# A change to a kernel

A Trainium2 kernel in raw Bass. Each change is traced through the code before it is run; then its result is given, and at the end why.

## The inputs

From the reference program:

~~~python
D_MODEL = 1024
BATCH = 1
SEQ = 1024
DEPTH = 1
DEC_BATCH = 8
DEC_SEQ = 1
PAST_LEN = 2048
PAGE_SIZE = 128
HEAD_DIM = 64
N_Q_HEADS = 8
N_KV_HEADS = 2
GQA_GROUP = N_Q_HEADS // N_KV_HEADS
WINDOW = 128
ROT_DIM = HEAD_DIM // 4
ROPE_THETA = 500000.0
N_HGRN_HEADS = 8
HGRN_DK = 64
HGRN_DV = 64
HGRN_CHUNK = 64
D_ATTN = N_Q_HEADS * HEAD_DIM
D_KV = N_KV_HEADS * HEAD_DIM
D_HGRN_K = N_HGRN_HEADS * HGRN_DK
D_HGRN = N_HGRN_HEADS * HGRN_DV
D_MIX = D_ATTN + D_HGRN
IN_SPLITS = (D_ATTN, D_KV, D_KV, D_HGRN_K, D_HGRN_K, D_HGRN, D_HGRN)
IN_COLS = sum(IN_SPLITS)
D_FF = 2816
EPS = 1e-6
NEG_INF = -1e30
kernel_name = "hymba_swa_sink_hgrn2_macaron_step"
_drawn_inputs = setup_inputs
def setup_inputs(seed: int = 0) -> dict:
    key = jax.random.key(seed)
    ks = jax.random.split(key, 24)
    f32 = jnp.float32
    def w(k, shape, fan_in):
        return jax.random.normal(k, shape, f32) * fan_in ** -0.5
    def gain(k, shape):
        return 1.0 + 0.05 * jax.random.normal(k, shape, f32)
    win_keep = min(WINDOW, PAST_LEN)
    return {
        "x_prompt": jax.random.normal(ks[0], (BATCH, SEQ, D_MODEL), f32),
        "x_sample": jax.random.normal(ks[1], (DEC_BATCH, DEC_SEQ, D_MODEL), f32),
        "cache_win_k": jax.random.normal(ks[2], (DEPTH, DEC_BATCH, win_keep, N_KV_HEADS, HEAD_DIM), f32),
        "cache_win_v": jax.random.normal(ks[3], (DEPTH, DEC_BATCH, win_keep, N_KV_HEADS, HEAD_DIM), f32),
        "state_hgrn": 0.3 * jax.random.normal(ks[4], (DEPTH, DEC_BATCH, N_HGRN_HEADS, HGRN_DK, HGRN_DV), f32),
        "ffn1_pre_g": gain(ks[5], (DEPTH, D_MODEL)),
        "ffn1_post_g": gain(ks[6], (DEPTH, D_MODEL)),
        "ffn1_w_gu": w(ks[7], (DEPTH, D_MODEL, 2 * D_FF), D_MODEL),
        "ffn1_w_down": w(ks[8], (DEPTH, D_FF, D_MODEL), D_FF),
        "mix_pre_g": gain(ks[9], (DEPTH, D_MODEL)),
        "mix_post_g": gain(ks[10], (DEPTH, D_MODEL)),
        "w_in": w(ks[11], (DEPTH, D_MODEL, IN_COLS), D_MODEL),
        "attn_sinks": 0.5 * jax.random.normal(ks[12], (DEPTH, N_Q_HEADS), f32),
        "hgrn_lb": 0.1 * jax.random.normal(ks[13], (DEPTH + 1, D_HGRN_K), f32),
        "hgrn_out_g": gain(ks[14], (DEPTH, HGRN_DV)),
        "w_out": w(ks[15], (DEPTH, D_MIX, D_MODEL), D_MIX),
        "ffn2_pre_g": gain(ks[16], (DEPTH, D_MODEL)),
        "ffn2_post_g": gain(ks[17], (DEPTH, D_MODEL)),
        "ffn2_w_gu": w(ks[18], (DEPTH, D_MODEL, 2 * D_FF), D_MODEL),
        "ffn2_w_down": w(ks[19], (DEPTH, D_FF, D_MODEL), D_FF),
    }
def setup_inputs(seed=0):
    import zlib
    import numpy as np
    out = dict(_drawn_inputs(seed))
    spreads = {}
    factors = {'attn_sinks': 8.0, 'ffn2_post_g': 3.614}
    for name, (base, spread) in spreads.items():
        noise = np.random.default_rng([zlib.crc32(name.encode()), seed]).standard_normal(out[name].shape)
        drawn = base * np.exp(spread * noise) if base else spread * noise
        out[name] = __import__('jax').numpy.asarray(drawn.astype(out[name].dtype))
    for name, factor in factors.items():
        out[name] = (out[name] * factor).astype(out[name].dtype)
    return out
~~~

## The kernel

This version passes the check below. Parts that the changes do not touch are left out, as marked.

~~~python
from contextlib import ExitStack
import numpy as np
import concourse.bass as bass
from concourse import mybir
F32 = mybir.dt.float32
F32R = mybir.dt.float32r
U32 = mybir.dt.uint32
BF16 = mybir.dt.bfloat16
ALU = mybir.AluOpType
ACT = mybir.ActivationFunctionType
AX_X = mybir.AxisListType.X
P = 128
D_MODEL, D_FF = 1024, 2816
N_PROMPT, N_SAMPLE, PAST_LEN = 1024, 8, 2048
TOK = N_PROMPT + N_SAMPLE
NG = 3
GW = TOK // NG
KT = D_MODEL // P
HT = D_FF // P
HEAD, N_HEADS, N_KV, GQA = 64, 8, 2, 4
WINDOW, ROT, THETA = 128, 16, 500000.0
EPS, NEG = 1e-6, -2.0 ** 100
CH = 128
# ... lines 24 to 29 left out
FFN_STEPS = HT // 2
FFN_GRANULES, FFN_UNITS = 6, 4 * NG + NG * KT
G_IN = FFN_STEPS * FFN_GRANULES
# ... lines 33 to 38 left out
UNIT_CREDIT, EVAC_CREDIT, READY_CREDIT = FFN_UNITS, NG, 3
# ... lines 40 to 44 left out
V_GAIN = {"ffn1_pre": 0, "ffn1_post": 8, "mix_pre": 16, "mix_post": 24, "ffn2_pre": 32, "ffn2_post": 40}
PRE = {-1: V_GAIN["ffn1_pre"], 0: V_GAIN["mix_pre"], 1: V_GAIN["ffn2_pre"]}
# ... lines 47 to 61 left out
def build(nc, ins, outs):
    ctx = ExitStack()
    with ctx:
# ... lines 65 to 77 left out
        vecs = put("vecs", [P, NV], F32)
        half_gain = put("half_gain", [P, 2, KT], F32)
        lb = put("lb", [P, 3, TPH], F32)
        ident = put("ident", [P, P], F32)
        ones = put("ones", [P, P], F32)
        eps = put("eps", [P, 1], F32)
        head_ones = put("head_ones", [P, P], F32)
        rms = put("rms", [P, NG, GW], F32)
        raw = [put(f"raw{s}", [P, 1024], F32) for s in range(2)]
        w_hi = [put(f"w_hi{s}", [P, 1024], F32R) for s in range(2)]
        w_lo = [put(f"w_lo{s}", [P, 1024], F32R) for s in range(2)]
        x_at = at[0]
        x_hi = put("x_hi", [P, NG, KT, GW], F32R)
        x_lo = put("x_lo", [P, NG, KT, GW], F32R)
        x_end = zone = at[0]
        y = put("y", [P, NG, KT, GW], F32)
        resid = put("resid", [P, NG, KT, GW], F32)
        h_at = at[0]
        h = put("h", [P, NG, 4, GW], F32R)
        sq_bufs = [put("sq_a", [P, KT, GW], F32), put("sq_b", [P, KT, GW], F32, h_at + 4 * GW * 4)]
# ... lines 98 to 113 left out
        A = put("A", [P, N_HEADS, CH], F32)
        v_at = at[0]
        V = put("V", [P, N_CH, P], F32)
# ... lines 117 to 131 left out
        Q = put("Q", [P, TPH, TOK], F32)
# ... lines 133 to 136 left out
        F, KG, HI, v_raw, HG = (FK[:, 0], FK[:, 3]), (FK[:, 1], FK[:, 4]), FK[:, 2], FK[:, 4], FK[:, 0:4]
# ... lines 138 to 165 left out
        PS = ctx.enter_context(nc.psum_tensor("PS", [P, 8, 512], F32))
        raw_full = [sem(f"raw_full{s}") for s in range(3)]
        for n in ("consts_in w_gained w_hi_done w_ready unit_done unit_evac x_split_lo x_split_hi x_new y_scaled "
                  "sq_done ss_done sq_folded y_folded root_done rms_done spilled gain_done ones_done y_zero silu_done "
                  "h_ready mixc_in rope_in smp_in out_in win_out sig_done fmax_done ln_done rot_done rot_read roped vtp_done "
                  "vtok_done scan_done vt_done vc_done gend_done a_done kd_done divided "
                  "band_done dif0 dif1 dif2 dif3 dif4 dif5 dec0 dec1 dec2 dec3 dec4 dec5 dec6 dec7 qk0 qk1 qk2 qk3 qk4 qk7 "
                  "lvl0 lvl1 lvl2 lvl3 lvl4 "
                  "kdt_done kdtc_done o_done oc_done s_done st_done mem_zero sc_done es_ready es_done "
                  "exp_done rd_done pt_done ptc_done att_done attc_done csq_done css_done croot_done "
# ... lines 176 to 182 stand in the diff
        norms = [("S", 0, g) for g in range(NG)]
        norms += [("F", 0, g) for g in range(NG)] + [("S", 1, g) for g in range(NG)]
        norms += [("F", 1, 0), ("F", 1, 1), ("S", 2, 0), ("F", 1, 2), ("S", 2, 1), ("S", 2, 2)]
# ... lines 186 to 201 stand in the diff
            def store_stream(b, to, then=lambda g: None):
                for g in range(NG):
                    then(g)
                    sp.wait_ge(S["x_new"], NG * b + g + 1)
                    sp.dma_start(to[g], resid[:, g]).then_inc(S["spilled"], 16)
            def ffn1_step(i, first):
                for o in range(2 if first else 0, 4):
# ... lines 209 to 218 stand in the diff
            load(G_IN, 0, ins["w_in"][0])
            load(G_IN + 1, 1, ins["w_in"][1])
            load(G_IN + 2, 0, ins["w_in"][2])
            store_stream(0, outs["x1"], lambda g: load(G_IN + 3, 1, ins["w_in"][3]) if g == 1 else None)
            sp.wait_ge(S["rms_done"], norm_no[("S", 1, NG - 1)] + 1)
            sp.dma_start(rope_c[:], ins["rope"][0]).then_inc(S["rope_in"], 16)
            sp.dma_start(rope_s[:], ins["rope"][1]).then_inc(S["rope_in"], 16)
            sp.dma_start(rot[:], ins["rot"]).then_inc(S["rope_in"], 16)
            sp.dma_start(mixc[:], ins["mixc"]).then_inc(S["mixc_in"], 16)
            sp.dma_start(band[:], ins["band"]).then_inc(S["mixc_in"], 16)
            for n in range(4, EARLY + 2):
                load(G_IN + n, n % 2, ins["w_in"][n])
# ... lines 231 to 234 left out
            for n in range(EARLY + 2, IN_TILES):
                load(G_IN + n, n % 2, ins["w_in"][n])
            for o in range(2):
                load(G_OUT + o, o, ins["w_out"][o])
            def load_out(k, after=2):
                sp.wait_ge(S["w_ready"], G_OUT + k + after)
                sp.dma_start((o_raw if k % 3 == 2 and k < 2 * KT else raw[k % 3])[:], ins["w_out"][k % KT]).then_inc(raw_full[k % 3], 16)
            load_out(3, 1)
            sp.wait_ge(S["unit_done"], UNIT_CREDIT + U_OUT)
            sp.dma_start(state_s[:], ins["state"]).then_inc(S["smp_in"], 16)
            sp.dma_start(k_win_s[:], ins["k_cache"]).then_inc(S["smp_in"], 16)
            sp.dma_start(v_win_s[:], ins["v_cache"]).then_inc(S["smp_in"], 16)
            load_out(4, 1)
            sp.wait_ge(S["o_done"], BODIES)
            sp.dma_start(o_raw[:], ins["w_out"][2]).then_inc(raw_full[2], 16)
# ... lines 250 to 302 left out
        def _(pe):
            pe.sem_inc(S["unit_done"], UNIT_CREDIT)
            def unit(bank, u, pairs):
                pe.wait_ge(S["unit_evac"], u + 1)
                last = len(pairs) - 1
                for k, (w, v) in enumerate(pairs):
# ... lines 309 to 311 left out
                    mm = nc.tensor.matmul(PS[:, bank, :GW], wl, vh, start=False, stop=(k == last))
# ... lines 313 to 331 left out
            def norm_sum(n):
# ... lines 333 to 337 left out
                else:
                    pe.wait_ge(S["sq_done"], i + 1)
                tiles = KT // 2 if n in fold_no or n in y_fold_no else KT
                if i >= 2:
                    pe.wait_ge(S["root_done"], i - 1)
                for m in range(tiles):
                    mm = nc.tensor.matmul(PS[:, 3 + i % 2, :GW], ones[:], sq_bufs[sq_no[n]][:, m, :],
                                          start=(m == 0), stop=(m == tiles - 1))
                mm.then_inc(S["ss_done"], 1)
            def border_units(b, n, u):
                def ready(g):
                    if b >= 0 and g == 0:
                        norm_sum(("F", b, 1))
                        norm_sum(("F", b, 2))
                    pe.wait_ge(S["x_split_lo"], NG * (b + 1) + g + 1)
                pair_by_group(n, u, ready, lambda g: norm_sum(("S", b + 1, g)))
            def down(g, i, u, step_h, tiles=range(KT)):
                pe.wait_ge(S["h_lo_done"], step_h + NG + g + 1)
                for m in tiles:
                    unit((g * KT + m) % 3, u + 12 + g * KT + m,
                         [((w_hi[1 + t][:, m * P:(m + 1) * P], w_lo[1 + t][:, m * P:(m + 1) * P]),
                           (h[:, g, 2 * t, :], h[:, g, 2 * t + 1, :])) for t in range(2)])
            def ffn(n0, u0, f, b):
                def step(i, first, last):
                    u, step_h = u0 + 36 * i, 6 * FFN_STEPS * f + 6 * i
                    for o in range(2 if first else 0, 4):
                        project(n0 + 6 * i + o, o % 3, u + 3 * o)
                    pe.wait_ge(S["w_ready"], READY_CREDIT + n0 + 6 * i + 6)
                    for g in range(NG - 1 if last else NG):
                        down(g, i, u, step_h)
                    if last:
                        down(NG - 1, i, u, step_h, range(KT // 2))
                        norm_sum(("F", b, 0))
                        down(NG - 1, i, u, step_h, range(KT // 2, KT))
                step(0, True, False)
# ... lines 373 to 381 stand in the diff
                s, u = n % 2, U_IN + 3 * n
                pe.wait_ge(S["w_ready"], READY_CREDIT + G_IN + n + 1)
                for g in range(NG):
                    unit(g, u + g, [((w_hi[s][:, k * P:(k + 1) * P], w_lo[s][:, k * P:(k + 1) * P]),
                                     (x_hi[:, g, k, :], x_lo[:, g, k, :])) for k in range(KT)])
                    if g in hooks:
                        hooks[g]()
            def rotate(r):
                src = Q[:, r - 1] if r else KR
                if r == 0:
                    pe.wait_ge(S["rope_in"], 48)
                    pe.wait_ge(S["root_done"], norm_no[("S", 1, NG - 1)] + 1)
                for g in range(NG):
                    evacs = 3 * (T_Q + r - 1) + g + 1 if r else 2 * g + 1
                    pe.wait_ge(S["unit_evac"], EVAC_CREDIT + U_IN + evacs)
# ... lines 397 to 400 left out
            def values_by_token():
                pe.wait_ge(S["unit_evac"], EVAC_CREDIT + U_IN + 6)
                for j in range(N_CH):
                    mm = nc.tensor.transpose(PS[:, 6 + j // 4, (j % 4) * P:(j % 4 + 1) * P], v_raw[:, j * CH:(j + 1) * CH], ident[:])
                mm.then_inc(S["vtp_done"], 1)
# ... lines 406 to 410 left out
            def half_unit(v, part):
                n, g, bank, s = tile_of(v)
# ... lines 413 to 417 left out
                for k in range(part * KT // 2, (part + 1) * KT // 2):
                    wh, wl = w_hi[s][:, k * P:(k + 1) * P], w_lo[s][:, k * P:(k + 1) * P]
                    vh, vl = x_hi[:, g, k, :], x_lo[:, g, k, :]
                    nc.tensor.matmul(PS[:, bank, :GW], wh, vh, start=(k == 0), stop=False)
                    nc.tensor.matmul(PS[:, bank, :GW], wh, vl, start=False, stop=False)
                    mm = nc.tensor.matmul(PS[:, bank, :GW], wl, vh, start=False, stop=(k == KT - 1))
                if part == 1:
                    mm.then_inc(S["unit_done"], 1)
            def head_sums(n, j0, j1, bank):
                pe.wait_ge(S["csq_done"], n + 1)
                for j in range(j0, j1):
                    mm = nc.tensor.matmul(PS[:, bank + j - j0, :GW], head_ones[:], c_sq[:, j, :], start=True, stop=True)
                mm.then_inc(S["css_done"], 1)
            def body(i):
# ... lines 432 to 440 left out
                def level(l):
# ... lines 442 to 451 left out
                    for j in range(TPH):
                        for o in range(2):
# ... lines 454 to 460 left out
                            mm = nc.tensor.matmul(out, k, q, start=True, stop=True)
                    mm.then_inc(S[f"lvl{l}"], 1)
                def values():
# ... lines 464 to 469 left out
                    for j in range(N_CH):
                        mm = nc.tensor.transpose(PS[:, 6 + j // 4, (j % 4) * P:(j % 4 + 1) * P], HI[:, j * CH:(j + 1) * CH], ident[:])
# ... lines 472 to 483 left out
                def scores(h):
                    for j in range(2):
                        for n in range(2):
                            mm = nc.tensor.matmul(PS[:, 4 + n, j * w:(j + 1) * w], Q[half(n), 2 * h + j, c * CH:(c + 1) * CH],
                                                  KR[half(n), k0 * CH:(c + 1) * CH], start=False, stop=True, skip_group_check=True)
                    mm.then_inc(S["sc_done"], 1)
                def probs_by_key(h):
# ... lines 491 to 494 left out
                    for q in range(GQA):
                        for a in range(na):
                            at_ = (q % 2) * w + a * CH
                            mm = nc.tensor.transpose(PS[:, 4 + q // 2, at_:at_ + CH], sm[:, h, q * w + a * CH:q * w + (a + 1) * CH], ident[:])
                    mm.then_inc(S["pt_done"], 1)
                def attend(h):
# ... lines 501 to 506 left out
                    for a in range(na):
                        for n in range(2):
                            mm = nc.tensor.matmul(PS[half(n), 6, h * 2 * CH:(h + 1) * 2 * CH], v_tok[:, k0 + a, half(n)], pv[:, n, a],
                                                  start=(a == 0), stop=(a == na - 1))
                    mm.then_inc(S["att_done"], 1)
                def keys_by_token():
# ... lines 513 to 518 left out
                    for j in range(TPH):
                        mm = nc.tensor.transpose(PS[:, 7, j * P:(j + 1) * P], dd[:, 6, j, :], ident[:])
                    mm.then_inc(S["kdt_done"], 1)
                def states():
                    pe.wait_ge(S["kdtc_done"], i + 1)
                    pe.wait_ge(S["a_done"], 5 * i + 5)
                    for j in range(TPH):
                        for o in range(2):
                            mm = nc.tensor.matmul(PS[half(o), 2, j * HEAD:(j + 1) * HEAD], kdT[:, j * P + HEAD * o:j * P + HEAD * (o + 1)],
                                                  V[:, TPH * b + j, half(o)], start=True, stop=True)
                    mm.then_inc(S["s_done"], 1)
                def outputs():
# ... lines 531 to 536 left out
                    for j in range(TPH):
                        for o in range(2):
                            mm = nc.tensor.matmul(PS[half(o), 7, j * CH:(j + 1) * CH], V[:, TPH * b + j, half(o)], A[:, TPH * o + j, :],
# ... lines 540 to 579 left out
            def out_part(k, a):
# ... lines 581 to 588 left out
                hi, lo = (o_hi, o_lo) if k % 3 == 2 and k < 2 * KT else (w_hi[k % 3], w_lo[k % 3])
                for j in range(a * KT // 2, (a + 1) * KT // 2):
                    wh, wl, vh, vl = hi[:, j * P:(j + 1) * P], lo[:, j * P:(j + 1) * P], x_hi[:, g, j, :], x_lo[:, g, j, :]
                    nc.tensor.matmul(PS[:, k % 3, :GW], wh, vh, start=(j == 0), stop=False)
                    nc.tensor.matmul(PS[:, k % 3, :GW], wh, vl, start=False, stop=False)
                    mm = nc.tensor.matmul(PS[:, k % 3, :GW], wl, vh, start=False, stop=(j == KT - 1))
# ... lines 595 to 601 left out
            def sample_scores():
                pe.wait_ge(S["kcol_done"], 1)
                pe.wait_ge(S["croot_done"], 3)
                for b in range(N_SAMPLE):
                    for n in range(2):
                        mm = nc.tensor.matmul(PS[:, 4 + n, b * GQA:(b + 1) * GQA], k_win_s[half(n), b, :], Q[half(n), :, N_PROMPT + b],
                                              start=True, stop=True)
                mm.then_inc(S["s_scored"], 1)
            def sample_outputs(t):
# ... lines 611 to 615 left out
                for b in range(N_SAMPLE):
                    for o in range(2):
                        at_ = t * N_SAMPLE + b
                        mm = nc.tensor.matmul(PS[half(o), 6, at_:at_ + 1], state_s[half(o), t, b, :], qf[half(o), t, b:b + 1],
# ... lines 620 to 622 left out
            def sample_attend():
                pe.wait_ge(S["pTs_done"], 1)
                pe.wait_ge(S["vrow_in"], 16)
                for b in range(N_SAMPLE):
                    for n in range(2):
                        at_ = n * N_SAMPLE + b
                        mm = nc.tensor.matmul(PS[half(n), 3, :].rearrange("p (x j b) -> p x j b", x=16, b=N_SAMPLE)[:, 0, :, b],
# ... lines 630 to 679 left out
            def last_sum(part):
# ... lines 681 to 684 left out
                for m in range(2):
                    mm = nc.tensor.matmul(PS[:, 3 + i % 2, :GW], ones[:], sq_bufs[sq_no[("F", 1, 2)]][:, KT // 2 * part + m, :],
# ... lines 687 to 689 left out
            def pair_unit(g, o, halves=False):
                if g == 0:
                    pe.wait_ge(S["w_ready"], READY_CREDIT + G_FFN2 + o + 1)
                bank = (2 * g + o) % 3
                pe.wait_ge(S["unit_evac"], U_FFN2 + 2 * g + o + 1)
                for k in range(KT):
                    if halves and k % (KT // 2) == 0:
                        pe.wait_ge(S["x2_low"], 2 * k // KT + 1)
                    wh, wl, vh, vl = w_hi[o][:, k * P:(k + 1) * P], w_lo[o][:, k * P:(k + 1) * P], x_hi[:, g, k, :], x_lo[:, g, k, :]
                    nc.tensor.matmul(PS[:, bank, :GW], wh, vh, start=(k == 0), stop=False)
                    nc.tensor.matmul(PS[:, bank, :GW], wh, vl, start=False, stop=False)
                    mm = nc.tensor.matmul(PS[:, bank, :GW], wl, vh, start=False, stop=(k == KT - 1))
                mm.then_inc(S["unit_done"], 1)
            last_sum(0)
            pe.wait_ge(S["x_split_lo"], NG * 2 + 1)
# ... lines 705 to 708 left out
            pe.wait_ge(S["x_split_lo"], NG * 2 + 2)
# ... lines 710 to 714 left out
            ffn(G_FFN2, U_FFN2, 1, 2)
            for g in range(1, NG):
                norm_sum(("F", 2, g))
        @block.gpsimd
        def _(pool):
            nc.gpsimd.memset(ones[:], 1.0).then_inc(S["ones_done"], 1)
            nc.gpsimd.memset(eps[:], EPS).then_inc(S["ones_done"], 1)
            def border_pool(b):
                for g in range(NG):
                    n = ("S", b + 1, g)
# ... lines 725 to 731 stand in the diff
            pool.wait_ge(S["spilled"], 16 * NG)
            pool.wait_ge(S["sq_done"], norm_no[("S", 1, NG - 1)] + 1)
            pool.wait_ge(S["x_split_lo"], 2 * NG)
            nc.gpsimd.memset(St[:], 0.0).then_inc(S["mem_zero"], 1)
            def batch(ap, b):
                return ap[:, b * TPH * CH:(b + 1) * TPH * CH].rearrange("p (j c) -> p j c", j=TPH)
            def body(i):
# ... lines 739 to 743 left out
                nc.gpsimd.tensor_tensor(dd[:, 6], gb[:, :, CH - 1:CH].broadcast_to([P, TPH, CH]), gb,
                                        ALU.subtract).then_inc(S["dif5"], 1)
# ... lines 746 to 749 left out
            def low_attention(g):
                pool.wait_ge(S["cat_hi_a"], g + 1)
                nc.gpsimd.tensor_tensor(x_lo[:, g, 0:TPH], Q[:, :, g * GW:(g + 1) * GW],
                                        x_hi[:, g, 0:TPH].bitcast(F32), ALU.subtract).then_inc(S["cat_lo_a"], 1)
# ... lines 754 to 761 left out
            nc.gpsimd.tensor_tensor(state_s[:], state_s[:], kv_s[:], ALU.add).then_inc(S["snew_done"], 1)
            low_attention(2)
            pool.wait_ge(S["x_new"], 2 * NG)
            nc.gpsimd.memset(y[:], 0.0).then_inc(S["y_zero"], 1)
        @block.scalar
        def _(act):
            def split_hi(s, use, prior_unit):
                act.wait_ge(raw_full[s], 16 * use + 16)
                act.wait_ge(S["unit_done"], UNIT_CREDIT + prior_unit)
                nc.scalar.activation(w_hi[s][:], raw[s][:], ACT.Copy).then_inc(S["w_hi_done"], 1)
            def square(n, src):
                prior = [m for m in norms[:norm_no[n]] if sq_no[m] == sq_no[n]]
                if prior:
                    act.wait_ge(S["ss_done"], norm_no[prior[-1]] + 1)
                nc.scalar.activation(sq_bufs[sq_no[n]][:], src, ACT.Square, scale=D_MODEL ** -0.5).then_inc(S["sq_done"], 1)
            def inverse(n):
                i = norm_no[n]
                kind, b, g = n
                act.wait_ge(S["ss_done"], i + 1)
                if i >= 2:
                    act.wait_ge(S["rms_done"], i - 1)
                nc.scalar.activation(root[:, i % 2, :], PS[:, 3 + i % 2, :GW], ACT.Ln, bias=eps[:]).then_inc(S["root_done"], 1)
                act.wait_ge(S["root_done"], i + 1)
                if kind == "F" and g == 2:
                    act.wait_ge(S["x_new"], NG * b + 1)
                dst = rms[:, g, :] if kind == "S" else rms_y[:, g % 2, :]
                nc.scalar.activation(dst, root[:, i % 2, :], ACT.Exp, scale=-0.5).then_inc(S["rms_done"], 1)
            def gained_hi(b, g):
                for m in range(KT):
                    nc.scalar.activation(x_hi[:, g, m], resid[:, g, m], ACT.Copy, scale=vecs[:, PRE[b] + m:PRE[b] + m + 1])\
                        .then_inc(S["x_split_hi"], 1)
            def border_act(b, y_evac, first_pair):
                def square_y(g):
# ... lines 795 to 827 stand in the diff
                hi(2)
                square_x(2)
                inverse(("S", b + 1, 1))
                inverse(("S", b + 1, 2))
            def ffn(u0, f, slot_uses, b, next_pair):
                def silus(i, t, first):
                    for g in range(NG):
                        act.wait_ge(S["unit_evac"], EVAC_CREDIT + u0 + 36 * i + 6 * t + (2 * g if first and t == 0 else g) + 1)
                        nc.scalar.activation(silu_g[:, g], silu_g[:, g], ACT.Silu).then_inc(S["silu_done"], 1)
                def h_his(i, t):
                    for g in range(NG):
                        act.wait_ge(S["h_ready"], 6 * FFN_STEPS * f + 6 * i + 3 * t + g + 1)
                        if t == 0 and g == 0:
                            act.wait_ge(S["unit_done"], UNIT_CREDIT + u0 + 36 * i)
                        nc.scalar.activation(h[:, g, 2 * t, :], prod[:, g], ACT.Copy).then_inc(S["h_hi_done"], 1)
                def step(i, first, last):
                    u = u0 + 36 * i
                    use = lambda s, k: slot_uses[s] + 2 * i + k
                    if not first:
                        split_hi(1, use(1, 0), u)
                    if first:
                        if f == 0:
                            split_hi(2, use(2, 0), u)
                        silus(i, 0, first)
                    else:
                        silus(i, 0, first)
                        split_hi(2, use(2, 0), u)
                    if first:
                        split_hi(0, use(0, 1), u + 6)
                        h_his(i, 0)
                    else:
                        h_his(i, 0)
                        split_hi(0, use(0, 1), u + 3)
                    silus(i, 1, first)
                    split_hi(1, use(1, 1), u + 6)
                    split_hi(2, use(2, 1), u + 9)
                    h_his(i, 1)
                    if not last:
                        split_hi(0, use(0, 2), u + 12)
                step(0, True, False)
                with act.Fori(1, FFN_STEPS - 1) as i:
                    step(i, False, False)
                step(FFN_STEPS - 1, False, True)
# ... lines 871 to 886 stand in the diff
                split_hi(n % 2, 22 + n // 2, U_IN + prior)
            def batch(ap, b):
                return ap[:, b * TPH * CH:(b + 1) * TPH * CH].rearrange("p (j c) -> p j c", j=TPH)
            def first_decays(i):
                act.wait_ge(S["dif0"], i + 1)
                nc.scalar.activation(dd[:, 1], dd[:, 0], ACT.Exp, scale=-1.0).then_inc(S["dec1"], 1)
                act.wait_ge(S["dec1"], i + 1)
# ... lines 894 to 897 left out
            def sigmoid(t):
                act.wait_ge(S["unit_evac"], EVAC_CREDIT + U_IN + 3 * (T_F + 3 * t + 1))
# ... lines 900 to 903 left out
                nc.scalar.activation(F[t % 2], F[t % 2], ACT.Ln).then_inc(S["ln_done"], 1)
            for n in range(2, 4):
                in_split(n)
            act.wait_ge(S["vtp_done"], 1)
            act.wait_ge(S["mem_zero"], 1)
            nc.scalar.activation(v_tok[:].rearrange("p j c -> p (j c)"), PS[:, 6:8, :].rearrange("p a b -> p (a b)"),
                                 ACT.Copy).then_inc(S["vtok_done"], 1)
# ... lines 911 to 916 stand in the diff
            sigmoid(0)
            in_split(EARLY)
            logs(0)
            first_decays(0)
            decay(0, 1)
            decay(0, 2)
            in_split(EARLY + 1)
            gs = lambda r, g: r[:, :, g * GW:(g + 1) * GW]
            def head_squares(g):
# ... lines 926 to 928 left out
                nc.scalar.activation(c_sq[:], gs(HQ, g), ACT.Square, scale=HEAD ** -0.5).then_inc(S["csq_done"], 1)
            def head_log(g, j0, j1, bank):
                if g:
                    act.wait_ge(S["co_done"], g)
                nc.scalar.activation(c_root[:, j0:j1], PS[:, bank:bank + j1 - j0, :GW], ACT.Ln, bias=eps[:]).then_inc(S["croot_done"], 1)
            def head_exp(g, n):
                act.wait_ge(S["croot_done"], n)
                nc.scalar.activation(c_root[:], c_root[:], ACT.Exp, scale=-0.5).then_inc(S["crms_done"], 1)
            def hi_attention(g):
                act.wait_ge(S["attc_done"], BODIES if g else BODIES - 1)
                nc.scalar.activation(x_hi[:, g, 0:TPH], gs(Q, g), ACT.Copy).then_inc(S["cat_hi_a"], 1)
            def hi_hgrn(g):
                act.wait_ge(S["ch_done"], g + 1)
                nc.scalar.activation(x_hi[:, g, TPH:], gs(HQ, g), ACT.Copy).then_inc(S["cat_hi_h"], 1)
# ... lines 943 to 1045 left out
            def square_y(g):
                act.wait_ge(S["unit_evac"], EVAC_CREDIT + U_OUT + KT * (g + 1))
                square(("F", 1, g), y[:, g])
# ... lines 1049 to 1125 left out
            split_hi(0, 41, U_OUT + 22)
            split_hi(1, 41, U_OUT + 23)
            square_last(1)
            square_x(1)
            split_hi(2, 30, U_OUT + 24)
            inverse(("F", 1, 2))
            for a in range(2):
                if a:
                    act.wait_ge(S["x_new"], 2 * NG)
                else:
                    act.wait_ge(S["x2_half"], 1)
                for m in range(KT // 2 * a, KT // 2 * (a + 1)):
                    nc.scalar.activation(x_hi[:, 2, m], resid[:, 2, m], ACT.Copy, scale=vecs[:, PRE[1] + m:PRE[1] + m + 1])\
                        .then_inc(S["x2_hi"], 1)
            inverse(("S", 2, 1))
            square_x(2)
            inverse(("S", 2, 2))
            ffn(U_FFN2, 1, [41, 41, 30], 2, lambda: None)
        @block.vector
        def _(dve):
# ... lines 1146 to 1152 stand in the diff
            dve.wait_ge(S["gain_done"], 2)
            def split_lo(n, s):
                dve.wait_ge(S["w_hi_done"], n + 1)
                nc.vector.tensor_tensor(w_lo[s][:], raw[s][:], w_hi[s][:].bitcast(F32), ALU.subtract)\
                    .then_inc(S["w_ready"], 1)
            def fold(n):
                q = sq_bufs[sq_no[n]]
                dve.wait_ge(S["sq_done"], norm_no[n] + 1)
                nc.vector.tensor_tensor(q[:, 0:KT // 2], q[:, 0:KT // 2], q[:, KT // 2:], ALU.add).then_inc(S["y_folded"], 1)
            def finish(b, g, between=lambda: None):
                dve.wait_ge(S["rms_done"], norm_no[("F", b, g)] + 1)
# ... lines 1164 to 1167 left out
                dve.wait_ge(resid_full[g], 16 if b == 0 else 32)
                for m in range(KT):
                    st = nc.vector.scalar_tensor_tensor(resid[:, g, m, :], y[:, g, m, :], GAIN_F[b][:, m:m + 1],
                                                        resid[:, g, m, :], ALU.mult, ALU.add)
                st.then_inc(S["x_new"], 1)
            def gained_low(b, g):
                for m in range(KT):
                    dve.wait_ge(S["x_split_hi"], KT * (NG * (b + 1) + g) + m + 1)
                    low = nc.vector.scalar_tensor_tensor(x_lo[:, g, m], resid[:, g, m], vecs[:, PRE[b] + m:PRE[b] + m + 1],
                                                         x_hi[:, g, m].bitcast(F32), ALU.mult, ALU.subtract)
                low.then_inc(S["x_split_lo"], 1)
# ... lines 1179 to 1190 stand in the diff
                    lo(0)
                finish(b, 1)
                finish(b, 2, (lambda: lo(1)) if b < 2 else lambda: None)
                if b < 2:
                    lo(2)
            def ffn(n0, u0, f, b, next_pair, hooks={}):
                def evac(u):
                    dve.wait_ge(S["unit_done"], UNIT_CREDIT + u + 1)
                def step(i, first, last):
                    u, n = u0 + 36 * i, n0 + 6 * i
                    for t in range(2):
                        by_group = first and t == 0
                        def gate(g):
                            v = 2 * g if by_group else g
                            evac(u + 6 * t + v)
                            nc.vector.tensor_tensor(silu_g[:, g], PS[:, v % 3, :GW], rms[:, g], ALU.mult).then_inc(S["unit_evac"], 1)
                        def up(g):
                            v = 2 * g + 1 if by_group else 3 + g
                            evac(u + 6 * t + v)
                            nc.vector.tensor_tensor(prod[:, g], PS[:, v % 3, :GW], rms[:, g], ALU.mult).then_inc(S["unit_evac"], 1)
                        def gated(g):
                            v = 2 * g + 1 if by_group else 3 + g
                            dve.wait_ge(S["unit_evac"], EVAC_CREDIT + u + 6 * t + v + 1)
                            dve.wait_ge(S["silu_done"], 6 * FFN_STEPS * f + 6 * i + 3 * t + g + 1)
                            nc.vector.tensor_tensor(prod[:, g], prod[:, g], silu_g[:, g], ALU.mult).then_inc(S["h_ready"], 1)
                        def h_lo(g):
                            dve.wait_ge(S["h_hi_done"], 6 * FFN_STEPS * f + 6 * i + 3 * t + g + 1)
                            nc.vector.tensor_tensor(h[:, g, 2 * t + 1, :], prod[:, g], h[:, g, 2 * t, :].bitcast(F32),
                                                    ALU.subtract).then_inc(S["h_lo_done"], 1)
                        if by_group:
                            for g in range(NG):
                                if g == NG - 1:
                                    split_lo(n + 2, 2)
                                dve.wait_ge(S["rms_done"], norm_no[("S", 2 * f, g)] + 1)
# ... lines 1225 to 1249 left out
                    for d in range(NG * KT):
# ... lines 1251 to 1253 left out
                        if not last and d == KT:
                            split_lo(n + 6, 0)
                        evac(u + 12 + d)
                        nc.vector.tensor_tensor(y[:, g, m, :], y[:, g, m, :], PS[:, d % 3, :GW], ALU.add).then_inc(S["unit_evac"], 1)
# ... lines 1258 to 1261 left out
                border_dve(b, next_pair)
            def splits(n):
                return lambda: (split_lo(n, 0), split_lo(n + 1, 1))
            seq(nc.vector.tensor_tensor(lb[:, 0], vecs[:, V_LB0:V_LB0 + TPH], vecs[:, V_LB1:V_LB1 + TPH], ALU.max))
            seq(nc.vector.tensor_tensor(lb[:, 1], vecs[:, V_LB1:V_LB1 + TPH], lb[:, 0], ALU.subtract))
            seq(nc.vector.tensor_tensor(lb[:, 0], vecs[:, V_LB0:V_LB0 + TPH], lb[:, 0], ALU.subtract))
            dve.wait_ge(S["cleared"], 1)
            seq(nc.vector.tensor_tensor(lb[:, 2], lb[:, 0], lb[:, 1], ALU.add))
# ... lines 1270 to 1277 stand in the diff
                if n < T_Q:
                    dst = (KR, v_raw)[n][:, cols]
                elif n < T_F:
                    dst = Q[:, n - T_Q, cols]
                elif n < T_G:
                    dst = (F[t % 2], HQ[:, t], HI)[part][:, cols]
                else:
                    dst = HG[:, n - T_G, cols]
                dve.wait_ge(S["unit_done"], UNIT_CREDIT + U_IN + u + 1)
                if T_F <= n < T_G and part == 1:
                    ev = nc.vector.scalar_tensor_tensor(dst, PS[:, bank, :GW], HEAD ** -0.5, rms[:, g], ALU.mult, ALU.mult)
                else:
                    ev = nc.vector.tensor_tensor(dst, PS[:, bank, :GW], rms[:, g], ALU.mult)
                ev.then_inc(S["unit_evac"], 1)
            def in_split(n):
                split_lo(G_IN + n, n % 2)
            for g in range(NG):
                dve.wait_ge(S["rms_done"], norm_no[("S", 1, g)] + 1)
# ... lines 1296 to 1394 left out
            def body(i):
                t, b, na = i // 2, i % 2, 2 if i else 1
                w = na * CH
                def unit_end(x, i=i):
# ... lines 1399 to 1402 left out
                    n, g, bank, s = tile_of(v)
# ... lines 1404 to 1519 left out
            def out_split(k):
                hi, lo, src = (o_hi, o_lo, o_raw) if k % 3 == 2 and k < 2 * KT else (w_hi[k % 3], w_lo[k % 3], raw[k % 3])
                dve.wait_ge(S["w_hi_done"], G_OUT + k + 1)
                nc.vector.tensor_tensor(lo[:], src[:], hi[:].bitcast(F32), ALU.subtract).then_inc(S["w_ready"], 1)
            def out_evac(k):
                dve.wait_ge(S["unit_done"], UNIT_CREDIT + U_OUT + k + 1)
                nc.vector.tensor_copy(y[:, k // KT, k % KT, :], PS[:, k % 3, :GW]).then_inc(S["unit_evac"], 1)
# ... lines 1527 to 1545 left out
            def last_fold(a):
# ... lines 1547 to 1551 left out
                lo, hi = KT // 2 * a, KT // 2 * a + 2
# ... lines 1553 to 1567 left out
            def last_low(a):
                for m in range(KT // 2 * a, KT // 2 * (a + 1)):
                    dve.wait_ge(S["x2_hi"], m + 1)
                    low = nc.vector.scalar_tensor_tensor(x_lo[:, 2, m], resid[:, 2, m], vecs[:, PRE[1] + m:PRE[1] + m + 1],
# ... lines 1572 to 1674 left out
def tables():
    ident = np.eye(P, dtype=np.float32)
    head_ones = np.kron(np.eye(2), np.ones((HEAD, HEAD))).astype(np.float32)
# ... lines 1678 to 1700 left out
def kernel(**inputs):
# ... lines 1702 to 1717 left out
    q, k, v, hq, hf, hi, hg = np.split(w_in, np.cumsum([512, 128, 128, 512, 512, 512])[:6], axis=1)
# ... lines 1719 to 1735 left out
    ins = {k: nc.dram_tensor("in_" + k, v.shape, F32, kind="ExternalInput").ap() for k, v in arrays.items()}
# ... lines 1737 to 1748 left out
    sp = r["out_state"].reshape(2, HEAD, TPH, HEAD).transpose(2, 0, 1, 3).reshape(1, 1, N_HEADS, HEAD, HEAD)
# ... lines 1750 to 1754 left out
~~~

## The check

Each version is built for the chip and then run in the instruction-level simulator with its race detector on. The run must end, and the outputs must be finite and agree with the reference within bounds. A version can fail by a data race, a semaphore race, a deadlock, NaN or inf, wrong values, a read of memory that it has not written, or a refusal by the build. The simulator fills memory that was never written with NaN and refuses most reads of bytes that still belong to an earlier tile.

## Change 1, to the kernel above

~~~diff
--- before.py
+++ after.py
@@ -176,7 +176,7 @@
                   "crms_done co_done cg_done ch_done cat_hi_a cat_hi_h cat_lo_a cat_lo_h "
                   "s_turned vrow_done hv_done vrow_in qf_done hv_out hv_in kcol_done y2_sq y2_folded y2_scaled x2_half x2_hi x2_low s_scored s_o_done sT_done hqs_done sT_turned s_max s_exp "
                   "s_prob sP_turned pTs_done s_att_done s_attc_done kv_done sdec_done snew_done half_in "
-                  "h_hi_done h_lo_done dve_seq cleared").split():
+                  "h_hi_done h_lo_done dve_seq cleared vecs_in x0_in0 x0_in1 x0_in2 x0_low x0_sq x0_folded").split():
             sem(n)
         resid_full = [sem(f"resid_full{g}") for g in range(NG)]
         S = sems
@@ -186,16 +186,13 @@
         norms += [("F", 2, g) for g in range(NG)]
         norm_no = {n: i for i, n in enumerate(norms)}
         sq_no = {n: 1 if n in (("F", 0, 2), ("S", 0, 1), ("S", 1, 1), ("S", 2, 0), ("S", 2, 1), ("S", 2, 2), ("F", 2, 2)) else 0 for n in norms}
-        fold_no = {n: k for k, n in enumerate(n for n in norms if n[0] == "S")}
+        fold_no = {n: k for k, n in enumerate(n for n in norms if n[0] == "S" and n[1])}
         y_fold_no = {n: k for k, n in enumerate(n for n in norms if n[0] == "F" and (n[2] == 0 or n == ("F", 1, 1)))}
         GAIN_F = {0: half_gain[:, 0, :], 1: vecs[:, V_GAIN["mix_post"]:V_GAIN["mix_post"] + 8], 2: half_gain[:, 1, :]}
         block = ctx.enter_context(nc.Block())
         @block.sync
         def _(sp):
-            sp.dma_start(resid[:, 0], ins["x"][0]).then_inc(resid_full[0], 16)
-            sp.dma_start(vecs[:], ins["vecs"]).then_inc(S["consts_in"], 16)
-            sp.dma_start(ident[:], ins["ident"]).then_inc(S["consts_in"], 16)
-            sp.dma_start(head_ones[:], ins["head_ones"]).then_inc(S["consts_in"], 16)
+            sp.dma_start(vecs[:], ins["vecs"]).then_inc(S["vecs_in"], 16)
             def load(n, s, src):
                 sp.wait_ge(S["w_ready"], n + 2)
                 sp.dma_start(raw[s][:], src).then_inc(raw_full[s], 16)
@@ -209,10 +206,16 @@
                     load(6 * i + o, o % 3, ins["w_gu1"][4 * i + o])
                 for o in range(2):
                     load(6 * i + 4 + o, (4 + o) % 3, ins["w_down1"][2 * i + o])
+            def x_in(g):
+                sp.dma_start(resid[:, g, 0:KT // 2], ins["x"][g][:, 0:KT // 2]).then_inc(S[f"x0_in{g}"], 16)
+                sp.dma_start(resid[:, g, KT // 2:], ins["x"][g][:, KT // 2:]).then_inc(resid_full[g], 16)
             load(0, 0, ins["w_gu1"][0])
+            x_in(0)
             load(1, 1, ins["w_gu1"][1])
-            for g in range(1, NG):
-                sp.dma_start(resid[:, g], ins["x"][g]).then_inc(resid_full[g], 16)
+            x_in(1)
+            x_in(2)
+            sp.dma_start(ident[:], ins["ident"]).then_inc(S["consts_in"], 16)
+            sp.dma_start(head_ones[:], ins["head_ones"]).then_inc(S["consts_in"], 16)
             ffn1_step(0, True)
             with sp.Fori(1, FFN_STEPS) as i:
                 ffn1_step(i, False)
@@ -373,9 +376,40 @@
                 with pe.Fori(1, FFN_STEPS - 1) as i:
                     step(i, False, False)
                 step(FFN_STEPS - 1, False, True)
+            def x_sum(g):
+                i = norm_no[("S", 0, g)]
+                pe.wait_ge(S["x0_folded"], 2 * g + 2)
+                if i >= 2:
+                    pe.wait_ge(S["root_done"], i - 1)
+                for m in (0, 1, 4, 5):
+                    mm = nc.tensor.matmul(PS[:, 3 + i % 2, :GW], ones[:], sq_bufs[sq_no[("S", 0, g)]][:, m, :], start=(m == 0), stop=(m == 5))
+                mm.then_inc(S["ss_done"], 1)
+            def x_units(g, o):
+                if g == 0:
+                    pe.wait_ge(S["w_ready"], READY_CREDIT + o + 1)
+                bank = (2 * g + o) % 3
+                pe.wait_ge(S["unit_evac"], 2 * g + o + 1)
+                for k in range(KT):
+                    if o == 0 and k == 0:
+                        pe.wait_ge(S["x0_low"], g + 1)
+                    if o == 0 and k == KT // 2:
+                        pe.wait_ge(S["x_split_lo"], g + 1)
+                    wh, wl, vh, vl = w_hi[o][:, k * P:(k + 1) * P], w_lo[o][:, k * P:(k + 1) * P], x_hi[:, g, k, :], x_lo[:, g, k, :]
+                    nc.tensor.matmul(PS[:, bank, :GW], wh, vh, start=(k == 0), stop=False)
+                    nc.tensor.matmul(PS[:, bank, :GW], wh, vl, start=False, stop=False)
+                    mm = nc.tensor.matmul(PS[:, bank, :GW], wl, vh, start=False, stop=(k == KT - 1))
+                mm.then_inc(S["unit_done"], 1)
             pe.wait_ge(S["ones_done"], 1)
-            pe.wait_ge(S["consts_in"], 48)
-            border_units(-1, 0, 0)
+            x_units(0, 0)
+            x_sum(0)
+            x_units(0, 1)
+            x_units(1, 0)
+            x_units(1, 1)
+            x_sum(1)
+            x_units(2, 0)
+            x_sum(2)
+            x_units(2, 1)
+            pe.wait_ge(S["consts_in"], 32)
             ffn(0, 0, 0, 0)
             border_units(0, G_IN, U_IN)
             def early_tile(n, hooks):
@@ -725,7 +759,6 @@
                     q = sq_bufs[sq_no[n]]
                     pool.wait_ge(S["sq_done"], norm_no[n] + 1)
                     nc.gpsimd.tensor_tensor(q[:, 0:KT // 2], q[:, 0:KT // 2], q[:, KT // 2:], ALU.add).then_inc(S["sq_folded"], 1)
-            border_pool(-1)
             nc.gpsimd.memset(y[:], 0.0).then_inc(S["y_zero"], 1)
             border_pool(0)
             pool.wait_ge(S["x_new"], NG)
@@ -795,33 +828,23 @@
                     act.wait_ge(S["unit_evac"], EVAC_CREDIT + y_evac[g])
                     square(("F", b, g), y[:, g])
                 def hi(g):
-                    if b < 0:
-                        act.wait_ge(S["consts_in"], 48)
-                        act.wait_ge(resid_full[g], 16)
-                    else:
-                        act.wait_ge(S["x_new"], NG * b + g + 1)
+                    act.wait_ge(S["x_new"], NG * b + g + 1)
                     gained_hi(b, g)
                 def square_x(g):
                     square(("S", b + 1, g), resid[:, g])
-                if b >= 0:
-                    square_y(0)
-                    inverse(("F", b, 0))
-                    square_y(1)
-                    square_y(2)
-                    first_pair()
-                    if b < 2:
-                        hi(0)
-                    inverse(("F", b, 1))
-                    if b == 2:
-                        inverse(("F", b, 2))
-                        return
-                else:
+                square_y(0)
+                inverse(("F", b, 0))
+                square_y(1)
+                square_y(2)
+                first_pair()
+                if b < 2:
                     hi(0)
+                inverse(("F", b, 1))
+                if b == 2:
+                    inverse(("F", b, 2))
+                    return
                 square_x(0)
-                if b >= 0:
-                    inverse(("F", b, 2))
-                else:
-                    first_pair()
+                inverse(("F", b, 2))
                 hi(1)
                 square_x(1)
                 inverse(("S", b + 1, 0))
@@ -871,16 +894,37 @@
                 act.preload_act_table_set("natural_log_exp_and_others")
                 border_act(b, [u0 + 36 * (FFN_STEPS - 1) + 12 + KT * (g + 1) for g in range(NG)], next_pair)
             act.wait_ge(S["ones_done"], 2)
+            act.wait_ge(S["vecs_in"], 16)
             act.wait_ge(S["dve_seq"], 3)
             nc.scalar.activation(lb[:, 0:2], lb[:, 0:2], ACT.Exp).then_inc(S["cleared"], 1)
-            def ffn1_pair():
-                for s in range(2):
-                    split_hi(s, 0, -24)
+            def x_half(g, a):
+                if a:
+                    act.wait_ge(resid_full[g], 16)
+                else:
+                    act.wait_ge(S[f"x0_in{g}"], 16)
+                t = slice(KT // 2 * a, KT // 2 * (a + 1))
+                for m in range(t.start, t.stop):
+                    nc.scalar.activation(x_hi[:, g, m], resid[:, g, m], ACT.Copy, scale=vecs[:, PRE[-1] + m:PRE[-1] + m + 1])\
+                        .then_inc(S["x_split_hi"], 1)
+                if g == 2:
+                    act.wait_ge(S["ss_done"], 1)
+                nc.scalar.activation(sq_bufs[sq_no[("S", 0, g)]][:, t], resid[:, g, t], ACT.Square, scale=D_MODEL ** -0.5)\
+                    .then_inc(S["sq_done" if a else "x0_sq"], 1)
             def in_pair():
                 split_hi(0, 22, U_IN - 24)
                 split_hi(1, 22, U_IN)
             act.preload_act_table_set("natural_log_exp_and_others")
-            border_act(-1, None, ffn1_pair)
+            split_hi(0, 0, -24)
+            x_half(0, 0)
+            x_half(0, 1)
+            split_hi(1, 0, -24)
+            inverse(("S", 0, 0))
+            x_half(1, 0)
+            x_half(1, 1)
+            x_half(2, 0)
+            inverse(("S", 0, 1))
+            x_half(2, 1)
+            inverse(("S", 0, 2))
             ffn(0, 0, [0, 0, 0], 0, in_pair)
             def in_split(n):
                 prior = 5 if n == 2 else 3 * (n - 1)
@@ -911,6 +955,7 @@
             nc.scalar.activation(v_s[:], v_raw[:, N_PROMPT:], ACT.Copy).then_inc(S["vtok_done"], 1)
             for n in range(4, EARLY):
                 in_split(n)
+            act.wait_ge(S["consts_in"], 32)
             nc.scalar.activation(ident_b[:], ident[:], ACT.Copy).then_inc(S["band_done"], 1)
             act.wait_ge(S["mixc_in"], 32)
             nc.scalar.activation(band_b[:], band[:], ACT.Copy).then_inc(S["band_done"], 1)
@@ -1146,7 +1191,7 @@
             seq = Seq(dve, S["dve_seq"])
             dve.sem_inc(S["unit_evac"], EVAC_CREDIT)
             dve.sem_inc(S["w_ready"], READY_CREDIT)
-            dve.wait_ge(S["consts_in"], 48)
+            dve.wait_ge(S["vecs_in"], 16)
             for j, name in enumerate(("ffn1_post", "ffn2_post")):
                 nc.vector.tensor_scalar(half_gain[:, j, :], vecs[:, V_GAIN[name]:V_GAIN[name] + 8], 0.5, None, ALU.mult)\
                     .then_inc(S["gain_done"], 1)
@@ -1179,12 +1224,6 @@
             def border_dve(b, next_pair):
                 def lo(g):
                     gained_low(b, g)
-                if b < 0:
-                    lo(0)
-                    next_pair()
-                    lo(1)
-                    lo(2)
-                    return
                 finish(b, 0)
                 next_pair()
                 if b < 2:
@@ -1270,8 +1309,26 @@
             seq(nc.vector.reciprocal(lb[:, 2], lb[:, 2]))
             seq(nc.vector.tensor_tensor(lb[:, 0], lb[:, 0], lb[:, 2], ALU.mult))
             seq(nc.vector.tensor_scalar(lb[:, 1], lb[:, 0], -1.0, 1.0, ALU.mult, ALU.add))
-            border_dve(-1, splits(0))
-            ffn(0, 0, 0, 0, splits(G_IN))
+            def x_half(g, a):
+                t = slice(KT // 2 * a, KT // 2 * (a + 1))
+                for m in range(t.start, t.stop):
+                    dve.wait_ge(S["x_split_hi"], KT * g + m + 1)
+                    low = nc.vector.scalar_tensor_tensor(x_lo[:, g, m], resid[:, g, m], vecs[:, PRE[-1] + m:PRE[-1] + m + 1],
+                                                         x_hi[:, g, m].bitcast(F32), ALU.mult, ALU.subtract)
+                low.then_inc(S["x_split_lo" if a else "x0_low"], 1)
+                if a:
+                    dve.wait_ge(S["sq_done"], norm_no[("S", 0, g)] + 1)
+                else:
+                    dve.wait_ge(S["x0_sq"], g + 1)
+                q, lo, mid = sq_bufs[sq_no[("S", 0, g)]], t.start, t.start + 2
+                nc.vector.tensor_tensor(q[:, lo:mid], q[:, lo:mid], q[:, mid:t.stop], ALU.add).then_inc(S["x0_folded"], 1)
+            split_lo(0, 0)
+            x_half(0, 0)
+            x_half(0, 1)
+            split_lo(1, 1)
+            x_half(1, 0)
+            x_half(1, 1)
+            ffn(0, 0, 0, 0, splits(G_IN), {(0, 1): lambda: (x_half(2, 0), x_half(2, 1))})
             def evac(n, g, bank, u, scale=None):
                 cols = slice(g * GW, (g + 1) * GW)
                 t, part = (n - T_F) // 3, (n - T_F) % 3
~~~

### Trace

1. Hunks in order.
   - Seven semaphores are added: vecs_in, x0_in0..2, x0_low, x0_sq, x0_folded.
   - `fold_no` drops the ("S",0,g) norms.
   - SP: vecs goes to vecs_in. x arrives in halves (x0_in{g}, resid_full[g]). ident and head_ones move later, and consts_in now totals 32.
   - PE: `x_sum` and `x_units` replace `border_units(-1,0,0)`, on banks 0-2 for units and 3/4 for sums.
   - Pool: `border_pool(-1)` is removed.
   - ACT: `border_act` loses its b<0 paths; `x_half`, splits and inverses are written out; a consts_in wait is put before ident_b.
   - DVE: the vecs_in wait, the loss of the b<0 branch, `x_half`, and a hook (0,1) in the first ffn.

2. Names and counts. The printed names plus raw_full and resid_full come to about 140 semaphores, under the 256 on the core, of which some are reserved. No SBUF tensor is added. The slices `[:, g, 0:KT//2]` split 8 rows as 0:4 and 4:8, which covers all of x.

3. Could a consumer still expect consts_in at 48? Two DMAs now give 32. The printed waits are PE 32 before `ffn(0,0,0,0)` and ACT 32 before `ident_b`. `x_sum` reads `ones`, a Pool memset covered by `ones_done`, and needs neither table. ACT waits `vecs_in` 16 before any `scale=vecs[...]`, and DVE waits it before half_gain. No printed reader is left uncovered.

4. Halves of x. ACT `x_half(g,0)` waits `x0_in{g}`, and `x_half(g,1)` waits `resid_full[g]`. DVE reads resid[:,g,m] only after `x_split_hi >= KT*g+m+1`, which ACT posts after its own wait. `finish(0,g)` waits only `resid_full[g] >= 16`, now the second half. Does it touch the first half unordered? DVE passed `x_split_hi` for that half long before, so the chain through ACT orders it. The later value 32 still adds one reload to one initial increment.

5. x_split_hi numbers: ACT writes g=0 as 1..8, g=1 as 9..16, g=2 as 17..24. DVE waits 8g+m+1 in the same order. `x_split_lo` still gains one per group, total 3, so the border at b=0 keeps waiting from 4. `x0_low` reaches 1, 2, 3. PE waits x0_low g+1 for k=0..3 and x_split_lo g+1 for k=4..7. x_hi is covered too, because DVE waited for it before writing x_lo.

6. Squares and folds. For a=0, lo=0, mid=2, stop=4: q[0:2] += q[2:4]. For a=1, lo=4, mid=6, stop=8: q[4:6] += q[6:8]. `x_sum` takes m in (0,1,4,5), so all eight rows are in the sum; start is at 0 and stop at 5. It waits x0_folded 2, 4, 6. DVE folds wait x0_sq g+1 or sq_done g+1, matching the ACT increments. sq_done still gives one per S0 norm, so later `norm_no+1` values stand.

7. Buffer reuse. S(0,0) and S(0,2) use sq_a; S(0,1) uses sq_b. Does `x_half(2,0)` overwrite sq_a under a reader? ACT waits `ss_done >= 1`, posted by x_sum(0), itself after both folds. sq_b starts at h_at + 4*GW*4, so it covers h[:,1] and h[:,2]. The first h write is in `h_his(0,0)`, after `inverse(("S",0,1))` on ACT, which waited ss_done 2. PE's read of sq_b is therefore complete.

8. PSUM. x_sum uses bank 3 for i=0, 4 for i=1, 3 for i=2. For i=2 PE waits root_done 1, meaning ACT's Ln has read bank 3. Units: u=2g+o on bank u%3. Unit 3 waits unit_evac 4, credit 3 plus one evacuation, which is unit 0 from bank 0. Unit 5 waits 6, with units 0..2 evacuated. These match DVE's gate/up `v=2*g`, `2*g+1` and `v%3`. Units total 6, so ffn's o=2 starts at u=6 as its formula needs.

9. Weights. load(0) needs w_ready 2 and load(1) needs 3; the credit is 3. split_hi's prior -24 asks unit_done 36-24=12, met by the credit of 36. split_lo(0,0) waits w_hi_done 1 and split_lo(1,1) waits 2, in ACT's order. PE waits w_ready 4 and 5. load(2,2) waits 4, after split_lo(0,0).

10. Is there a cycle across ACT, DVE and PE?
    - DVE does split 0, both halves of group 0, split 1, both halves of group 1, then ffn.
    - ACT's `inverse(("S",0,0))` needs x_sum(0), which follows x_units(0,0); that needs only group 0 and weight 0. It closes.
    - rms_done 1 lets DVE gate(0) evacuate unit 0; x_units(1,1) then runs, then x_sum(1).
    - ACT meanwhile does x_half(1,*) and x_half(2,0); neither waits on more than ss_done 1. inverse S(0,1) then gives rms_done 2.
    - The hook writes group 2. Its second half needs ACT's x_half(2,1), which follows inverse S(0,1), already reached.
    - x_units(2,0) needs unit_evac 5 and x_split_lo 3. x_sum(2) follows, then inverse S(0,2), then ACT's ffn and split_hi(2), which DVE's split_lo(2,2) at g=2 awaits.

11. Is the hook early enough? It must run after group 1's rms wait and before split_lo(2,2) and any gated() wait on silu_done, since ACT's first silu follows inverse S(0,2). The lines that call hooks are left out (1225 to 1249). The `hooks` parameter already exists, and key (0,1) fits a place in the by_group loop. Nothing printed contradicts it, but the placement is not confirmed.

12. Removed Pool block. sq_folded no longer counts S0, and `fold_no` now begins at 0 with S(1,0), so both sides shift by three. y's memset runs earlier, into a region with no printed earlier user. The norm_sum wait itself is left out; printed uses go through membership in fold_no.

13. Legality. x_half uses ScalarE Copy/Square and VectorE SBUF operations, and the sums are fp32 matmuls into PSUM. ACT loads the Ln/Exp set before Ln. The Trainium skill warns that one engine's program order does not make a read-after-write safe; each fold here waits on ACT's semaphore, and the two folds of one group touch disjoint rows.

14. Weighing. Every printed count closes. The riskiest new access is ACT's square of group 2 into sq_a, closed by `act.wait_ge(S["ss_done"], 1)`. What remains is a possible deadlock if the unseen hook position is late. The forecast is a pass.

Verdict before the run: it passes the check (chance of passing: 83 in 100).

### Result

The version passed the check.

## Why change 1 passed

A near version failed with a semaphore race:

~~~text
SemaphoreRace: SP (I-137) waits for semaphore $233 x0_in >= 16, which can be met by SP (I-131) (incremented it to 16) and also by SP (I-135) (incremented it to 32): on hardware the wait may pass after either.
~~~

From that version to this one:

~~~diff
--- before.py
+++ after.py
@@ -177,5 +177,5 @@
                   "s_turned vrow_done hv_done vrow_in qf_done hv_out hv_in kcol_done y2_sq y2_folded y2_scaled x2_half x2_hi x2_low s_scored s_o_done sT_done hqs_done sT_turned s_max s_exp "
                   "s_prob sP_turned pTs_done s_att_done s_attc_done kv_done sdec_done snew_done half_in "
-                  "h_hi_done h_lo_done dve_seq cleared vecs_in x0_in x0_low x0_sq x0_folded").split():
+                  "h_hi_done h_lo_done dve_seq cleared vecs_in x0_in0 x0_in1 x0_in2 x0_low x0_sq x0_folded").split():
             sem(n)
         resid_full = [sem(f"resid_full{g}") for g in range(NG)]
@@ -208,7 +208,5 @@
                     load(6 * i + 4 + o, (4 + o) % 3, ins["w_down1"][2 * i + o])
             def x_in(g):
-                sp.dma_start(resid[:, g, 0:KT // 2], ins["x"][g][:, 0:KT // 2]).then_inc(S["x0_in"], 16)
-                if g:
-                    sp.wait_ge(S["x0_in"], 16 * g)
+                sp.dma_start(resid[:, g, 0:KT // 2], ins["x"][g][:, 0:KT // 2]).then_inc(S[f"x0_in{g}"], 16)
                 sp.dma_start(resid[:, g, KT // 2:], ins["x"][g][:, KT // 2:]).then_inc(resid_full[g], 16)
             load(0, 0, ins["w_gu1"][0])
@@ -904,5 +902,5 @@
                     act.wait_ge(resid_full[g], 16)
                 else:
-                    act.wait_ge(S["x0_in"], 16 * g + 16)
+                    act.wait_ge(S[f"x0_in{g}"], 16)
                 t = slice(KT // 2 * a, KT // 2 * (a + 1))
                 for m in range(t.start, t.stop):
~~~

The change was most fragile in how the first halves of `x` announce themselves. The three groups' loads are in flight close together, and ACT starts on each half as it lands. Here `x_in(g)` posts to its own `S[f"x0_in{g}"]`, and ACT waits `act.wait_ge(S[f"x0_in{g}"], 16)`. One DMA increments each semaphore once, so 16 has one meaning.

The near version posted all three to `x0_in`. For g = 1 it issued that DMA first and only then `sp.wait_ge(S["x0_in"], 16 * g)`, which is the wait for 16. The message says I-137 can be met by I-131 (to 16) or by I-135 (to 32): likely the first-half loads of groups 0 and 1. ACT's waits for `16 * g + 16` on that semaphore are open in the same way for g = 0 and g = 1, though the message does not name them; for g = 2 the value 48 needs all three loads.

The rule is in the message. The Trainium skill's DMA page agrees: two DMAs in flight on one semaphore let a wait for a partial count pass before the earlier one has fully landed, and giving each in-flight buffer its own semaphore avoids that.

The remaining order holds in code: `x0_low` and `x_split_lo` gate PE, `x0_folded` gates `x_sum`, and `act.wait_ge(S["ss_done"], 1)` guards `sq_a`.

On a chip. No chip run of this version is shown, and a pass in the simulator leaves that open.

The trace in hindsight. The forecast was right. Step 11 asks too much where it says the hook must run after group 1's rms wait: by the printed waits it needs only `gate(0)`'s evacuation of unit 0 before it, which lets `x_units(1,1)` and `x_sum(1)` run. Step 4 came closest to the decisive place: it matched ACT's waits to `x0_in{g}` and `resid_full[g]`, but it never asked whether an unordered increment that a wait does not count could also meet it, which is what the near version got wrong. Steps 5 to 10 close the other risks with counts that recompute: x_split_hi 8, 16, 24; x0_folded 2, 4, 6; unit 3 waits 4 and unit 5 waits 6; split_hi's prior gives 36 - 24 = 12.

Step 11 rested on left-out lines and a guess about the hook key (0,1); step 12 left the `norm_sum` wait unseen. The pass settles, for the simulator, that neither the hook's place nor that wait stops the run.

To carry over. When a load is split into pieces that are in flight together, check for every wait whether a DMA that it does not count increments the same semaphore and is ordered neither after the wait nor after the increments that it counts; if so, a partial count is ambiguous, and a semaphore per piece keeps it sound.
